# A change to a kernel

A Trainium2 kernel in raw Bass. Each change is traced through the code before it is run; then its result is given, and at the end why.

## The inputs

From the reference program:

~~~python
D_MODEL = 1024
BATCH = 1
SEQ = 1024
DEPTH = 1
GRID_W = 64
CTX_LEN = 256
EPS = 1e-6
ROPE_THETA = 10000.0
Q_BLOCK = 128
BRANCH_WIDTH = D_MODEL // 2
N_BRANCH = 3
DA_HEADS = 4
DA_V_DIM = BRANCH_WIDTH // DA_HEADS
DA_QK_DIM = DA_V_DIM // 2
POOL_WINDOWS = (2, 4, 8, 16)
POOL_GROUPS = 4
POOL_GROUP = BRANCH_WIDTH // POOL_GROUPS
WA_HEAD_DIM = 64
WA_HEADS = BRANCH_WIDTH // WA_HEAD_DIM
WA_KV_HEADS = 2
WA_GROUP = WA_HEADS // WA_KV_HEADS
WA_WINDOW = 128
WA_BLOCK = 128
D_FF = ((8 * D_MODEL + 3 * 256 - 1) // (3 * 256)) * 256
IN_SPLITS = (
    DA_HEADS * 2 * DA_QK_DIM,
    DA_HEADS * 2 * DA_QK_DIM,
    DA_HEADS * DA_V_DIM,
    BRANCH_WIDTH,
    WA_HEADS * WA_HEAD_DIM,
    WA_KV_HEADS * WA_HEAD_DIM,
    WA_KV_HEADS * WA_HEAD_DIM,
    N_BRANCH * D_MODEL,
)
kernel_name = 'hybrid_diffattn_pool_swa_adaln_block'
_drawn_inputs = setup_inputs
def setup_inputs(seed: int = 0) -> dict:
    key = jax.random.key(seed)
    ks = jax.random.split(key, 17)
    def nrm(k, shape, s):
        return jax.random.normal(k, shape, jnp.float32) * s
    return {
        'x': nrm(ks[0], (BATCH, SEQ, D_MODEL), 1.0),
        'c': nrm(ks[1], (BATCH, D_MODEL), 1.0),
        'ctx': nrm(ks[2], (BATCH, CTX_LEN, D_MODEL), 1.0),
        'c_ctx': nrm(ks[3], (D_MODEL,), 1.0),
        'w_ada': nrm(ks[4], (DEPTH, D_MODEL, 6 * D_MODEL), 0.5 * D_MODEL ** -0.5),
        'b_ada': nrm(ks[5], (DEPTH, 6 * D_MODEL), 0.02),
        'norm_g': 1.0 + nrm(ks[6], (DEPTH, 4, D_MODEL), 0.02),
        'w_in': nrm(ks[7], (DEPTH, D_MODEL, IN_WIDTH), D_MODEL ** -0.5),
        'da_lambda': nrm(ks[8], (DEPTH, 4, DA_QK_DIM), 0.1),
        'da_subln_g': 1.0 + nrm(ks[9], (DEPTH, DA_V_DIM), 0.02),
        'pool_w': nrm(ks[10], (DEPTH, POOL_GROUPS, POOL_GROUP, POOL_GROUP), POOL_GROUP ** -0.5),
        'pool_scale': 1.0 + nrm(ks[11], (DEPTH, BRANCH_WIDTH), 0.02),
        'wa_sink': nrm(ks[12], (DEPTH, WA_HEADS), 0.5),
        'w_branch': nrm(ks[13], (DEPTH, N_BRANCH, BRANCH_WIDTH, D_MODEL), BRANCH_WIDTH ** -0.5),
        'w_out': nrm(ks[14], (DEPTH, D_MODEL, D_MODEL), D_MODEL ** -0.5),
        'w_ffn_in': nrm(ks[15], (DEPTH, D_MODEL, 2 * D_FF), D_MODEL ** -0.5),
        'w_ffn_out': nrm(ks[16], (DEPTH, D_FF, D_MODEL), D_FF ** -0.5),
    }
def setup_inputs(seed=0):
    import zlib
    import numpy as np
    out = dict(_drawn_inputs(seed))
    spreads = {}
    factors = {'norm_g': 4.145, 'da_lambda': 5.024, 'da_subln_g': 8.0, 'pool_scale': 8.0, 'wa_sink': 8.0}
    for name, (base, spread) in spreads.items():
        noise = np.random.default_rng([zlib.crc32(name.encode()), seed]).standard_normal(out[name].shape)
        drawn = base * np.exp(spread * noise) if base else spread * noise
        out[name] = jnp.asarray(drawn.astype(out[name].dtype))
    for name, factor in factors.items():
        out[name] = (out[name] * factor).astype(out[name].dtype)
    return out
~~~

## The kernel

This version passes the check below. Parts that the changes do not touch are left out, as marked.

~~~python
import math
from contextlib import ExitStack
import numpy as np
import concourse.bass as bass
from concourse import mybir
F32 = mybir.dt.float32
F32R = mybir.dt.float32r
BF16 = mybir.dt.bfloat16
ALU = mybir.AluOpType
ACT = mybir.ActivationFunctionType
AX = mybir.AxisListType
P = 128
# ... lines 13 to 15 left out
TOK = SEQ + CTX
KC = D // P
TL = SEQ // P
TT = TOK // P
HALF = 512
NH = SEQ // HALF
GRID_W = 64
# ... lines 23 to 34 left out
FC = D_FF // P
# ... lines 36 to 40 left out
def parts_product(pe, out, stat, mov, first, last):
# ... lines 42 to 44 left out
    return pe.matmul(out, sl, mh, start=False, stop=last)
class Chain:
    def __init__(self, eng, sem, base=0):
        self.eng, self.sem, self.base, self.n = eng, sem, base, 0
    def did(self, ins):
        ins.then_inc(self.sem, 1)
        self.n += 1
    def settle(self):
        self.eng.wait_ge(self.sem, self.base + self.n)
    def link(self, ins):
        self.did(ins)
        self.settle()
def prepare(nc, sem, banks, io, keep):
# ... lines 58 to 60 left out
    UN = [(c, k) for c in range(3) for k in range(KC)]
    with ExitStack() as ctx:
        sb = lambda n, s, d=F32: ctx.enter_context(nc.sbuf_tensor(n, s, d))
        xt = sb("xt", [P, TT, D])
# ... lines 65 to 80 left out
        ss = sb("ss", [P, TT])
        rs = sb("rs", [P, TT])
# ... lines 83 to 87 left out
        turned, full_ready, hi_ready, dve = sem("pr_turned"), sem("pr_full"), sem("pr_hi"), sem("pr_dve")
# ... lines 89 to 113 left out
        def _(pe):
# ... lines 115 to 125 left out
            for u, (c, k) in enumerate(UN):
# ... lines 127 to 131 left out
                mm.then_inc(turned, 1)
        @block.scalar
        def _(act):
            act.wait_ge(small_in, 96)
            act.activation(econd[:], cond[:], ACT.Exp, scale=-1.0).then_inc(e_ready, 1)
            act.wait_ge(lam_dots, 1)
            act.activation(lamd[:, 2:4], lamd[:, 0:2], ACT.Exp).then_inc(lam_exp, 1)
            for t in range(TT):
# ... lines 140 to 148 left out
            for u, (c, k) in enumerate(UN):
                w = len(CH[c]) * P
                act.wait_ge(turned, u + 1)
# ... lines 152 to 154 left out
                act.activation(full[:, u % 4, 0:w], banks[u % 4][:, 0:w], ACT.Identity, scale=A[:, k, i:i + 1],
# ... lines 156 to 167 left out
        def _(v):
# ... lines 169 to 173 left out
            v.tensor_tensor(silu[:].rearrange("p k c -> p c k"), cond[:], econd[:], ALU.mult).then_inc(silu_ready, 1)
            ch.link(v.tensor_tensor(keep["silu_x"][:], cond[:, 0, :], econd[:, 0, :], ALU.mult))
            for i in range(2):
                ins = v.tensor_tensor_reduce(out=lamp[:, i, :], in0=lamv[:, 2 * i, :], in1=lamv[:, 2 * i + 1, :],
                                             scale=1.0, scalar=0.0, op0=ALU.mult, op1=ALU.add,
# ... lines 179 to 181 left out
            ch.did(v.scalar_tensor_tensor(out=neg_lam[:], in0=lamd[:, 3:4], scalar=-LAM_INIT, in1=lamd[:, 2:3],
                                          op0=ALU.add, op1=ALU.subtract))
            ch.link(v.tensor_scalar(sub_g[:], sub_g[:], 1.0 - LAM_INIT, None, ALU.mult))
            for c in range(3):
                a, b = CH[c][0], CH[c][-1] + 1
                v.wait_ge(sq_done, b)
                v.tensor_scalar(ss[:, a:b], ss[:, a:b], 1.0 / D, EPS, ALU.mult, ALU.add).then_inc(mean_ready, 1)
                v.wait_ge(rs_ready, c + 1)
                ch.link(v.reciprocal(rs[:, a:b], rs[:, a:b]))
                for t in CH[c]:
                    v.tensor_scalar(xt[:, t, :], xt[:, t, :], rs[:, t:t + 1], None, ALU.mult).then_inc(xn_ready, 1)
# ... lines 193 to 196 left out
            for i in range(2):
                ch.did(v.tensor_tensor(mod[:, :, i], banks[4][:, i:4 * KC:2], ada_b[:, 0:2 * KC], ALU.add))
            ch.settle()
            for i in range(2):
                v.scalar_tensor_tensor(out=A[:, :, i], in0=mod[:, KC:2 * KC, i], scalar=1.0, in1=norm_g[:, 0, :],
                                       op0=ALU.add, op1=ALU.mult).then_inc(ab_ready, 1)
# ... lines 203 to 208 left out
def project(nc, sem, banks, io, keep):
    h_hi, h_lo, ident = keep["h_hi"], keep["h_lo"], keep["ident"]
    with ExitStack() as ctx:
# ... lines 212 to 224 left out
        turned, st_ready, dve = sem("pj_turned"), sem("pj_st"), sem("pj_dve")
# ... lines 226 to 230 left out
        def tiles(kind):
            return TL if kind == "q" else TT
        LOOP_KINDS, LAST_KINDS = ("kv", "kv"), ("kv", "q")
        LAST = 2
        def item(it, j, t):
            return (it * 2 + j) * TT + t
        def uses(it, j, t):
            return (it * 2 + j) * (TT // 2) + t // 2
# ... lines 239 to 241 left out
        def _(sp):
            sp.dma_start(cosT[:], io["cosT"]).then_inc(table_in, 16)
            sp.dma_start(sinT[:], io["sinT"]).then_inc(table_in, 16)
            def turn(it, kinds, stacks, more):
                for j, kind in enumerate(kinds):
# ... lines 247 to 249 left out
                    for t in range(tiles(kind)):
                        col, units, has_v = content(kind, t)
# ... lines 252 to 267 left out
        def _(pe):
            def accumulate(it, j, t, kind):
                col, units, has_v = content(kind, t)
                bank = banks[(2 * j + t) % 4]
                pe.wait_ge(raw_ready, item(it, j, t) + 1)
                for k in range(KC):
                    if t == 0:
                        pe.wait_ge(w_lo_ready, it * 2 * KC + (j * KC + k + 1))
                    mm = parts_product(pe, bank[:, col:GW], (h_hi[:, k, t * P:(t + 1) * P], h_lo[:, k, t * P:(t + 1) * P]),
                                       (w_hi[j][:, k, col:GW], w_lo[j][:, k, col:GW]), k == 0, k == KC - 1)
                mm.then_inc(acc_done, 1)
            def turn_units(it, j, t, kind):
                col, units, has_v = content(kind, t)
# ... lines 281 to 285 left out
                mm.then_inc(turned, 1)
# ... lines 287 to 294 left out
            pe.sem_inc(turned, CR)
# ... lines 296 to 299 left out
        def _(act):
            def weight_hi(group, slot, k, landed):
                act.wait_ge(w_in[slot], landed)
                act.activation(w_hi[slot][:, k, :], w_raw[slot][:, k, :], ACT.Copy).then_inc(w_hi_ready, 1)
            def copy_units(it, j, t, kind):
                col, units, has_v = content(kind, t)
                act.wait_ge(turned, item(it, j, t) + 1 + CR)
# ... lines 307 to 309 left out
                ins = act.activation(st[t % 2][:, 0:n, :], banks[b][:, 0:n * P].rearrange("p (u n) -> p u n", n=P), ACT.Copy)
                if units > 4:
                    ins = act.activation(st[t % 2][:, 4:units, :],
                                         banks[b + 1][:, 0:(units - 4) * P].rearrange("p (u n) -> p u n", n=P), ACT.Copy)
                ins.then_inc(st_ready, 1)
            def turn(it, kinds, more):
                todo = [(j, t, kind) for j, kind in enumerate(kinds) for t in range(tiles(kind))]
                for i, (j, t, kind) in enumerate(todo):
                    col, units, has_v = content(kind, t)
# ... lines 319 to 321 left out
                    act.activation(raw[t % 2][:, col:GW], banks[(2 * j + t) % 4][:, col:GW], ACT.Copy).then_inc(raw_ready, 1)
# ... lines 323 to 328 left out
            act.sem_inc(raw_ready, 4)
            act.sem_inc(st_ready, CR)
            for s in range(2):
                act.sem_inc(st_out[s], 16)
                act.sem_inc(v_out[s], 16)
# ... lines 334 to 351 left out
        def _(v):
            def cut_tile(ch, it, j, t, kind):
                col, units, has_v = content(kind, t)
                src, c = raw[t % 2], cut[t % 2]
                v.wait_ge(raw_ready, item(it, j, t) + 1 + 4)
                v.wait_ge(turned, item(it, j, t) + 1)
                x = src[:, col:col + units * HD].rearrange("p (u d) -> p u d", d=HD)
                if t < TL:
# ... lines 360 to 362 left out
                    ch.did(v.tensor_tensor(rot[:, 0:units, :], x, cs, ALU.mult))
                    ch.did(v.tensor_tensor(swp[:, 0:units, 0:HD:2], x[:, :, 1:HD:2], sn[:, :, 0:HD:2], ALU.mult))
                    ch.link(v.tensor_tensor(swp[:, 0:units, 1:HD:2], x[:, :, 0:HD:2], sn[:, :, 1:HD:2], ALU.mult))
                    x = rot[:, 0:units, :]
                    ch.link(v.tensor_tensor(x, x, swp[:, 0:units, :], ALU.add))
                ch.did(v.tensor_copy(c[:, 0:units, 0, :], x))
                ch.settle()
                v.tensor_tensor(c[:, 0:units, 1, :], x, c[:, 0:units, 0, :].bitcast(F32), ALU.subtract)\
                 .then_inc(cut_ready, 1)
            OWN = 2 * (5 * TL + (TT - TL))
            v.sem_inc(cut_ready, CR)
            weight_lo(v, 0, 0)
            v.wait_ge(table_in, 32)
            def turn(it, kinds):
                ch = Chain(v, dve, it * OWN)
# ... lines 378 to 381 left out
            with v.Fori(0, LAST) as it:
                assert turn(it, LOOP_KINDS) == OWN
            turn(LAST, LAST_KINDS)
def wide_product(pe, outs, stat, movs, first, last):
# ... lines 386 to 389 left out
    for out, (mh, ml) in zip(outs, movs):
        mm = pe.matmul(out, sl, mh, start=False, stop=last)
    return mm
def features(nc, sem, banks, io, keep):
    h_hi, h_lo, psum = keep["h_hi"], keep["h_lo"], keep["psum"]
    silu_x, A2, B2, gate_row = keep["silu_x"], keep["A2"], keep["B2"], keep["gate_row"]
    G = len(POOL_WINDOWS)
    TILES = G + 3 * KC
# ... lines 398 to 402 left out
    with ExitStack() as ctx:
# ... lines 404 to 487 left out
        def _(pe):
# ... lines 489 to 506 left out
            pe.sem_inc(acc_done, 2)
# ... lines 508 to 531 left out
        def _(act):
            def weight_hi(f, slot, landed):
                act.wait_ge(w_in[slot], landed)
                act.wait_ge(acc_done, f + 1)
                act.activation(w_hi[slot][:], w_raw[slot][:], ACT.Copy).then_inc(w_hi_ready, 1)
            def gate(f, slot):
# ... lines 538 to 543 left out
                act.sem_inc(taken, 1)
            act.sem_inc(taken, 2)
            for n in range(NH):
                act.sem_inc(gst_out[n], 16)
# ... lines 548 to 550 left out
            act.activation(pw_hi[:], pw[:], ACT.Copy).then_inc(pw_ready, 1)
            act.wait_ge(upad_clear, 1)
            for g in range(G):
# ... lines 554 to 556 left out
                act.activation(upad[:, PAD:PAD + SEQ], psum[:, 2 * HALF * (g % 2):2 * HALF * (g % 2 + 1)],
                               ACT.Copy).then_inc(u_ready, 1)
                act.wait_ge(u_ready, g + 1)
                act.sem_inc(taken, 1)
# ... lines 561 to 574 left out
        def _(pool):
            pool.wait_ge(w_lo_ready, 2)
            with pool.Fori(1, TILES // 2) as it:
# ... lines 578 to 580 left out
        def _(v):
# ... lines 582 to 584 left out
            ch.did(v.memset(upad[:, 0:PAD], 0.0))
            ch.did(v.memset(upad[:, PAD + SEQ:], 0.0))
            ch.link(v.memset(ones[:], 1.0))
            v.sem_inc(upad_clear, 1)
            v.sem_inc(piece_used, 2)
            v.wait_ge(pw_ready, 1)
            v.tensor_tensor(pw_lo[:], pw[:], pw_hi[:].bitcast(F32), ALU.subtract).then_inc(pw_ready, 1)
            def branch(g):
# ... lines 593 to 595 left out
                v.tensor_scalar(yb[:], psum[:, 4 * HALF:6 * HALF], pscale[:, g:g + 1], None, ALU.mult).then_inc(yb_ready, 1)
            for g, w in enumerate(POOL_WINDOWS):
# ... lines 598 to 605 left out
                ch.link(v.tensor_tensor(other[:, 0:SEQ], src[:, PAD - w // 2:PAD - w // 2 + SEQ], inv, ALU.mult))
                ch.link(v.tensor_tensor(other[:, 0:SEQ], other[:, 0:SEQ], upad[:, PAD:PAD + SEQ], ALU.subtract))
                v.sem_inc(u_used, 1)
# ... lines 609 to 615 left out
            with v.Fori(0, A_TURNS) as it:
                own = Chain(v, dve, it * (4 * (KC - 1)) + n0)
                for q in range(4):
                    out = acc[:].rearrange("p (a n) -> p a n", n=AC)[:, it * 4 + q, :]
                    v.wait_ge(piece_in[q % 2], it * 32 + 16 * (q // 2) + 16)
                    own.link(v.tensor_scalar(out, piece[q % 2][:, 0, :], silu_x[:, 0:1], None, ALU.mult))
                    for k in range(1, KC):
                        ins = v.scalar_tensor_tensor(out=out, in0=piece[q % 2][:, k, :], scalar=silu_x[:, k:k + 1], in1=out,
                                                     op0=ALU.mult, op1=ALU.add)
# ... lines 625 to 629 left out
            v.sem_inc(ada_ready, 1)
# ... lines 631 to 633 left out
            v.sem_inc(row_used, 1)
            fin.did(v.tensor_copy(B2[:], m2[:, 0:KC]))
            fin.did(v.scalar_tensor_tensor(out=A2[:], in0=m2[:, KC:2 * KC], scalar=1.0, in1=ngT[:, 2, :], op0=ALU.add,
                                           op1=ALU.mult))
            for i in range(2):
# ... lines 639 to 642 left out
                v.tensor_tensor(out, out, grow, ALU.mult).then_inc(row_used, 1)
# ... lines 644 to 664 left out
def diff(nc, sem, banks, io, keep):
    psum, ident, neg_lam, o, ss = keep["psum"], keep["ident"], keep["neg_lam"], keep["o"], keep["o_ss"]
    TILES = 2 * TL
    LAG_TURN, LAG_AV = 2, 3
    COLS = [(0, HALF), (HALF, HALF), (2 * HALF, TOK - 2 * HALF)]
    with ExitStack() as ctx:
        sb = lambda n, s, d=F32: ctx.enter_context(nc.sbuf_tensor(n, s, d))
        heads = [keep["head0"], (sb("q_st1", [P, 2, SEQ], F32R), sb("k_st1", [P, 2, TOK], F32R), sb("k_sw1", [P, 2, TOK], F32R),
                                 sb("val1", [P, TT, P]))]
# ... lines 674 to 676 left out
        at = [sb(f"at{b}", [P, TT, P]) for b in range(2)]
# ... lines 678 to 681 left out
        rec = sb("rec", [P, 4, 2])
# ... lines 683 to 685 left out
        a_ready, av_done, o_ready, sq_done, dve = sem("da_a"), sem("da_av"), sem("da_o"), sem("da_sq"), sem("da_dve")
        turned, free = ([sem(f"da_{n}{b}") for b in range(2)] for n in ("turned", "free"))
        RING = ("last", "low", "high")
        KEYS = {"low": range(0, 4), "high": range(4, 8), "last": range(8, TT)}
        STEPS = TILES + LAG_AV
        USES = (3 * TILES + 2) // 2
        def slot(it, i, what):
            n = 3 * (i - LAG_TURN) + RING.index(what)
            return n % 2, it * USES + n // 2
        block = ctx.enter_context(nc.Block())
        @block.sync
        def _(sp):
            load_head(io, sp, 1, heads[1], head_in[1])
            for j in range(2):
                sp.wait_ge(av_done, TL * (j + 1))
                load_head(io, sp, 2 + j, heads[j], head_in[j])
            sp.wait_ge(av_done, TL * 3)
            load_window_qk(io, sp, 0, window_buffers(keep), keep["qk_in"])
        @block.tensor
        def _(pe):
            def use(it, i, what):
                b, used = slot(it, i, what)
                pe.wait_ge(free[b], used + 1)
                return b, banks[6 + b]
            def scores(it, i):
                j, t = i // TL, i % TL
                if t == 0:
                    pe.wait_ge(head_in[j], 80 * it + 80)
                for s in range(2):
                    pe.wait_ge(exp_done[s], it * TILES + i + 1)
                    q = q_st[j][:, s, t * P:(t + 1) * P]
                    for c, (c0, w) in enumerate(COLS):
                        out = banks[3 * s + c][:, 0:w]
                        pe.matmul(out, q, k_st[j][:, s, c0:c0 + w], start=True, stop=False)
                        mm = pe.matmul(out, q, k_sw[j][:, s, c0:c0 + w], start=False, stop=True)
                    mm.then_inc(sc_done[s], 1)
            def turn(it, t, i, what):
                b, bank = use(it, i, what)
                for n, k in enumerate(KEYS[what]):
                    mm = pe.transpose(bank[:, n * P:(n + 1) * P], a[t % 2][:, k * P:(k + 1) * P], ident[:])
                return b, mm
            def products(t, bank):
                for k in range(TT):
                    mm = pe.matmul(bank[:, 2 * P:3 * P], at[t % 2][:, k, :], val[t // TL][:, k, :], start=(k == 0), stop=(k == TT - 1))
                return mm
            with pe.Fori(0, 2) as it:
                for i in range(STEPS):
                    t = i - LAG_TURN
                    if i < TILES:
                        scores(it, i)
                    if t >= 0:
                        if t < TILES:
                            pe.wait_ge(a_ready, it * TILES + t + 3)
                            b, mm = turn(it, t, i, "last")
                        else:
                            b, bank = use(it, i, "last")
                        if t >= 1:
                            for what in ("low", "high"):
                                bb, used = slot(it, i - 1, what)
                                pe.wait_ge(free[bb], used + 2)
                            mm = products(t - 1, banks[6 + b])
                            mm.then_inc(av_done, 1)
                            pe.wait_ge(av_done, it * TILES + t)
                            pe.sem_inc(turned[b], 1)
                        else:
                            mm.then_inc(turned[b], 1)
                    if 0 <= t < TILES:
                        for what in ("low", "high"):
                            b, mm = turn(it, t, i, what)
                            mm.then_inc(turned[b], 1)
                pe.sem_inc(turned[slot(it, STEPS - 1, "low")[0]], 1)
        @block.scalar
        def _(act):
            def exp(it, i, s):
                N = it * TILES + i
                act.wait_ge(neg_ready[s], N + 1)
                act.wait_ge(sc_done[s], N + 1)
                act.wait_ge(a_ready, N + 1)
                act.activation(e[i % 2][s][:], psum[:, 3 * s * HALF:3 * s * HALF + TOK], ACT.Exp, scale=SCALE,
                               bias=neg_m[:, i % 2, s:s + 1], accum_out=sums[:, i % 2, s:s + 1]).then_inc(exp_done[s], 1)
            def copy_out(it, i, what):
                b, used = slot(it, i, what)
                act.wait_ge(turned[b], used + 1)
# ... lines 769 to 774 stand in the diff
                act.wait_ge(sq_done, it * TILES + t + 1)
                act.activation(junk[:], o[:, bass.ds(col, 1), :].rearrange("p a n -> p (a n)"), ACT.Square,
                               accum_out=ss[:, bass.ds(col, 1)]).then_inc(sq_done, 1)
            act.sem_inc(sq_done, 1)
            for s in range(2):
                act.sem_inc(exp_done[s], 1)
            with act.Fori(0, 2) as it:
# ... lines 782 to 793 stand in the diff
                v.wait_ge(sc_done[s], it * TILES + i + 1)
                ch.link(v.tensor_reduce(mx[:, s:s + 1], psum[:, 3 * s * HALF:3 * s * HALF + TOK], AX.X, ALU.max))
                v.tensor_scalar(neg_m[:, i % 2, s:s + 1], mx[:, s:s + 1], -SCALE, None, ALU.mult).then_inc(neg_ready[s], 1)
            def reciprocals(ch, it, i):
                for s in range(2):
                    v.wait_ge(exp_done[s], it * TILES + i + 2)
                ch.link(v.reciprocal(rec[:, i % 4, :], sums[:, i % 2, :]))
                ch.link(v.tensor_scalar(c1[:, i % 2:i % 2 + 1], rec[:, i % 4, 1:2], sums[:, i % 2, 0:1], neg_lam[:, 0:1],
                                        ALU.mult, ALU.mult))
            def combine(it, t):
                if t >= 2:
                    b, used = slot(it, t - 2 + LAG_TURN, "high")
# ... lines 806 to 841 stand in the diff
    o_da, ss, sub_g = keep["o"], keep["o_ss"], keep["sub_g"]
    UN = 2 * TL
    BAND = 3 * P
    KEYS = CTX + BAND
    GROUPS = DA_HEADS * TL // 4
    with ExitStack() as ctx:
        sb = lambda n, s, d=F32: ctx.enter_context(nc.sbuf_tensor(n, s, d))
        q_st, k_st, k_sw = window_buffers(keep)
        val = sb("wval", [P, TT, HD])
        e = [[sb(f"we{b}{s}", [P, KEYS]) for s in range(2)] for b in range(2)]
        pt = [sb(f"wpt{b}", [P, 2, KEYS // P, P]) for b in range(2)]
        o = [sb(f"wo{b}", [P, 2, HD]) for b in range(2)]
        ident_r, mask_r = sb("ident_r", [P, P], F32R), sb("mask_r", [P, BAND], F32R)
        mask = sb("mask", [P, BAND])
        sink, nsink = sb("sink", [P, WA_HEADS]), sb("nsink", [P, WA_HEADS])
        mx, neg_m, sums, es, rec = (sb("wmx", [P, 2]), sb("wneg_m", [P, 2, 2]), sb("wsums", [P, 2, 2]), sb("wes", [P, 2, 2]),
                                    sb("wrec", [P, 4, 2]))
        y_in = [sb(f"y_in{j}", [P, SEQ]) for j in range(2)]
        const_in, qk_in, v_in, y_landed = sem("wa_const_in"), keep["qk_in"], sem("wa_v_in"), [sem(f"wa_y_in{j}") for j in range(2)]
        const_ready, yb_hi_ready, yb_lo_ready = sem("wa_const"), sem("wa_yb_hi"), sem("wa_yb_lo")
        ss_ready, root_ready, da_ready, da_turned, ya_hi_ready, ya_lo_ready = (
            sem(f"wa_{n}") for n in ("ss", "root", "da", "da_turned", "ya_hi", "ya_lo"))
        sc_done, neg_ready, exp_done = ([sem(f"wa_{n}{s}") for s in range(2)] for n in ("sc", "neg", "exp"))
        es_in_ready, es_ready, o_ready, yc_hi_ready, dve = (sem(f"wa_{n}") for n in ("es_in", "es", "o", "yc_hi", "dve"))
        turned, free = ([sem(f"wa_{n}{b}") for b in range(4)] for n in ("turned", "free"))
        def tiles_of(u):
            blk = u // 2
            return [0, 1] + [2 + b for b in range(max(blk - 1, 0), min(blk + 2, TL))]
        def squares(u):
            todo = [(s, k) for s in range(2) for k in range(len(tiles_of(u)))]
            return [todo[n:n + 4] for n in range(0, len(todo), 4)]
        STEPS = UN + 3
        ring = {}
        for i in range(STEPS):
            if 0 <= i - 2 < UN:
                ring["av", i - 2, 0] = len(ring)
            if 0 <= i - 1 < UN:
                for part in range(len(squares(i - 1))):
                    ring["turn", i - 1, part] = len(ring)
            if 0 <= i - 3 < UN:
                ring["out", i - 3, 0] = len(ring)
        assert len(ring) % 4 == 0
        PER_BANK = len(ring) // 4
        def slot(kv, what, u, part=0):
            n = ring[what, u, part]
            return n % 4, kv * PER_BANK + n // 4
        block = ctx.enter_context(nc.Block())
        @block.sync
        def _(sp):
            def load_v(kv):
                v = io["vals"][DA_HEADS].rearrange("t p (g d) -> g p t d", g=WA_KV)[kv]
                sp.dma_start(val[:, 2:TT, :], v[:, 0:TL, :]).then_inc(v_in, 16)
                sp.dma_start(val[:, 0:2, :], v[:, TL:TT, :]).then_inc(v_in, 16)
            sp.dma_start(mask[:], io["mask"]).then_inc(const_in, 16)
            sp.dma_start(sink[:], io["wa_sink"].to_broadcast([P, WA_HEADS])).then_inc(const_in, 16)
            load_v(0)
            for j in range(2):
                sp.dma_start(keep["b_raw"][j][:], io["w_br"][j]).then_inc(keep["b_in"][j], 16)
            for n in range(BC):
                if n >= 2:
                    sp.wait_ge(yb_lo_ready, n - 1)
                sp.dma_start(y_in[n % 2][:], io["yb"][n]).then_inc(y_landed[n % 2], 16)
            for s in range(2):
                sp.wait_ge(sc_done[s], UN)
            load_window_qk(io, sp, 1, (q_st, k_st, k_sw), qk_in)
            b, used = slot(0, "av", UN - 1)
            sp.wait_ge(turned[b], used + 1)
            load_v(1)
        QK_DMAS, V_DMAS = 16 * (8 + WA_GROUP), 16 * 2
        @block.tensor
        def _(pe):
            def use(kv, what, u, part=0):
                b, used = slot(kv, what, u, part)
                pe.wait_ge(free[b], used + 1)
                return b, banks[4 + b]
            def scores(kv, u):
                blk, pair = u // 2, u % 2
                if u == 0:
                    pe.wait_ge(qk_in, QK_DMAS * kv + QK_DMAS)
                band = tiles_of(u)[2]
                width = (len(tiles_of(u)) - 2) * P
                for s in range(2):
# ... lines 924 to 927 left out
                    out, at = banks[2 * s + 1][:, 0:width], slice(band * P, band * P + width)
                    pe.matmul(out, q, k_st[:, at], start=True, stop=False)
                    pe.matmul(out, q, k_sw[:, at], start=False, stop=False)
# ... lines 931 to 933 left out
            def turn(kv, u):
                for s in range(2):
                    pe.wait_ge(exp_done[s], kv * UN + u + 2)
                for part, todo in enumerate(squares(u)):
# ... lines 938 to 940 left out
                    mm.then_inc(turned[b], 1)
            def products(kv, u):
                if u == 0:
                    pe.wait_ge(v_in, V_DMAS * kv + V_DMAS)
                for part in range(len(squares(u))):
                    b, used = slot(kv, "turn", u, part)
                    pe.wait_ge(free[b], used + 2)
# ... lines 948 to 953 left out
                mm.then_inc(turned[b], 1)
            def out(kv, u):
                pe.wait_ge(o_ready, kv * UN + u + 1)
                b, bank = use(kv, "out", u)
                pe.transpose(bank[:, 0:P], o[u % 2][:].rearrange("p s d -> p (s d)"), ident[:]).then_inc(turned[b], 1)
# ... lines 959 to 967 left out
            with pe.Fori(0, WA_KV) as kv:
                for i in range(STEPS):
# ... lines 970 to 978 left out
        def _(act):
            def exp(kv, u, s):
# ... lines 981 to 984 left out
                if u >= 2:
                    b, used = slot(kv, "turn", u - 2, len(squares(u - 2)) - 1)
                    act.wait_ge(turned[b], used + 1)
                act.activation(e[u % 2][s][:, 0:keys], psum[:, 2 * s * HALF + CTX:2 * s * HALF + CTX + keys], ACT.Exp, scale=SCALE,
# ... lines 989 to 992 left out
            def copy_out(kv, u):
                b, used = slot(kv, "turn", u, 0)
                act.wait_ge(turned[b], used + 1)
                act.activation(pt[u % 2][:, 0, 0:4, :], banks[4 + b].rearrange("p (k n) -> p k n", n=P), ACT.Copy)\
                   .then_inc(free[b], 1)
            def output_hi(kv, u):
                b, used = slot(kv, "out", u)
                act.wait_ge(turned[b], used + 1)
                dst = y_hi[2][:, bass.ds(kv * 2 + u % 2, 1), u // 2 * P:(u // 2 + 1) * P].rearrange("p a q -> p (a q)")
                act.activation(dst, banks[4 + b][:, 0:P], ACT.Copy).then_inc(yc_hi_ready, 1)
# ... lines 1003 to 1005 left out
            act.activation(mask_r[:], mask[:], ACT.Copy).then_inc(const_ready, 1)
            act.activation(ident_r[:], ident[:], ACT.Copy).then_inc(const_ready, 1)
            for s in range(2):
                act.sem_inc(exp_done[s], 1)
            for g in range(GROUPS):
                act.wait_ge(da_turned, g + 1)
                act.activation(y_hi[0][:, g // NH, g % NH * HALF:(g % NH + 1) * HALF], banks[g % 4], ACT.Copy,
                               scale=sub_g[:, 0:1]).then_inc(ya_hi_ready, 1)
            for n in range(BC):
                act.wait_ge(y_landed[n % 2], 16 * (n // 2 + 1))
                act.activation(y_hi[1][:, n, :], y_in[n % 2][:], ACT.Copy).then_inc(yb_hi_ready, 1)
            with act.Fori(0, WA_KV) as kv:
                for i in range(STEPS):
# ... lines 1019 to 1021 left out
                    if 0 <= i - 1 < UN:
                        copy_out(kv, i - 1)
# ... lines 1024 to 1034 left out
        def _(v):
            def maximum(ch, kv, u, s):
# ... lines 1037 to 1039 left out
                v.tensor_scalar(neg_m[:, u % 2, s:s + 1], mx[:, s:s + 1], -SCALE,
                                nsink[:, bass.ds(kv * WA_GROUP + 2 * (u % 2) + s, 1)], ALU.mult, ALU.min)\
                 .then_inc(neg_ready[s], 1)
            def sinks(kv, u):
                for s in range(2):
                    v.wait_ge(neg_ready[s], kv * UN + u + 1)
                v.tensor_tensor(es[:, u % 2, :], neg_m[:, u % 2, :], sink[:, bass.ds(kv * WA_GROUP + 2 * (u % 2), 2)], ALU.add)\
                 .then_inc(es_in_ready, 1)
            def reciprocals(ch, kv, u):
# ... lines 1049 to 1052 left out
                ch.link(v.reciprocal(rec[:, u % 4, :], sums[:, u % 2, :]))
            def output(kv, u):
                b, used = slot(kv, "av", u)
                v.wait_ge(turned[b], used + 1)
                v.tensor_tensor(o[u % 2][:], banks[4 + b][:, 0:P].rearrange("p (s d) -> p s d", s=2),
                                rec[:, u % 4, :].unsqueeze(2).to_broadcast([P, 2, HD]), ALU.mult).then_inc(o_ready, 1)
                v.wait_ge(o_ready, kv * UN + u + 1)
                v.sem_inc(free[b], 1)
            def copy_out(kv, u, part):
                b, used = slot(kv, "turn", u, part)
                v.wait_ge(turned[b], used + 1)
                for n0, s, k0, cnt in split_runs(squares(u)[part]):
                    ins = v.tensor_copy(pt[u % 2][:, s, k0:k0 + cnt, :],
                                        banks[4 + b][:, n0 * P:(n0 + cnt) * P].rearrange("p (k n) -> p k n", n=P))
                ins.then_inc(free[b], 1)
            def output_lo(kv, u):
                b, used = slot(kv, "out", u)
                v.wait_ge(yc_hi_ready, kv * UN + u + 1)
                at = (slice(None), bass.ds(kv * 2 + u % 2, 1), slice(u // 2 * P, (u // 2 + 1) * P))
                v.tensor_tensor(y_lo[2][at].rearrange("p a q -> p (a q)"), banks[4 + b][:, 0:P],
                                y_hi[2][at].rearrange("p a q -> p (a q)").bitcast(F32), ALU.subtract).then_inc(free[b], 1)
            def normalise(g):
                out = o_da[:, 4 * g:4 * g + 4, :]
                v.tensor_tensor(out, out, ss[:, 4 * g:4 * g + 4].unsqueeze(2).to_broadcast([P, 4, P]), ALU.mult)\
                 .then_inc(da_ready, 1)
            ch = Chain(v, dve)
            v.tensor_scalar(ss[:], ss[:], 1.0 / DA_V, EPS, ALU.mult, ALU.add).then_inc(ss_ready, 1)
# ... lines 1080 to 1083 left out
            for g in range(GROUPS):
                v.wait_ge(ya_hi_ready, g + 1)
                at = (slice(None), g // NH, slice(g % NH * HALF, (g % NH + 1) * HALF))
                v.scalar_tensor_tensor(out=y_lo[0][at], in0=banks[g % 4], scalar=sub_g[:, 0:1], in1=y_hi[0][at].bitcast(F32),
                                       op0=ALU.mult, op1=ALU.subtract).then_inc(ya_lo_ready, 1)
# ... lines 1089 to 1091 left out
            ch.link(v.tensor_scalar(nsink[:], sink[:], -1.0, None, ALU.mult))
            for b in range(4):
                v.sem_inc(free[b], 1)
            OWN = 4 * UN
            with v.Fori(0, WA_KV) as kv:
                ch = Chain(v, dve, kv * OWN + 2)
                for i in range(STEPS):
# ... lines 1099 to 1104 left out
                    if 0 <= i - 1 < UN:
                        for part in range(1, len(squares(i - 1))):
                            copy_out(kv, i - 1, part)
# ... lines 1108 to 1111 left out
                assert ch.n == OWN
# ... lines 1113 to 1120 left out
def merge(nc, sem, banks, io, keep):
# ... lines 1122 to 1124 left out
    with ExitStack() as ctx:
# ... lines 1126 to 1166 left out
        def _(act):
            with act.Fori(0, TURNS) as it:
                for j in range(2):
                    act.wait_ge(w_in[j], it * 16 + 16)
                    act.wait_ge(acc_done, (it * 2 + j) * 3 + 1)
                    act.activation(w_hi[j][:], w_raw[j][:], ACT.Copy).then_inc(w_hi_ready, 1)
# ... lines 1173 to 1182 left out
        def _(v):
            v.sem_inc(taken, 4)
            v.sem_inc(acc_done, 7)
            for j in range(2):
                weight_lo(v, j, j)
            OWN = 4
            with v.Fori(0, TURNS // 2) as it:
                ch = Chain(v, dve, it * OWN)
                for q in range(4):
# ... lines 1192 to 1194 left out
                    for i in range(3):
                        r = (3 * q + i) % 4
                        v.wait_ge(acc_done, t * 3 + i + 8)
                        ins = v.tensor_tensor(out if i == 0 else tmp[:], psum[:, 2 * r * HALF:2 * (r + 1) * HALF],
                                              g[q % 2][:, i, :], ALU.mult)
# ... lines 1200 to 1206 left out
                assert ch.n == OWN
def residual(nc, sem, banks, io, keep):
    psum, ident, m, h_hi, h_lo = keep["psum"], keep["ident"], keep["m"], keep["h2_hi"], keep["h2_lo"]
    A2, B2, row = keep["A2"], keep["B2"], keep["gate_row"]
    with ExitStack() as ctx:
# ... lines 1212 to 1222 left out
        x_ready, xn_ready, turned, full_ready, h_ready, dve = (sem(f"rs_{n}") for n in ("x", "xn", "turned", "full", "h", "dve"))
# ... lines 1224 to 1245 left out
        def _(pe):
            def turn(t):
# ... lines 1248 to 1253 left out
                mm.then_inc(turned, 1)
# ... lines 1255 to 1270 left out
        def _(act):
            def cut_m(t):
                if t >= 2:
                    act.wait_ge(acc_done, t - 1)
                act.activation(m_hi[t % 2][:], m[:, :, t * P:(t + 1) * P], ACT.Copy).then_inc(m_hi_ready, 1)
            cut_m(0)
            for k in range(KC):
                act.wait_ge(w_in[k % 2], 16 * (k // 2 + 1))
                act.activation(w_hi[:, k, :], w_raw[k % 2][:], ACT.Copy).then_inc(w_hi_ready, 1)
            cut_m(1)
            for t in range(TL):
# ... lines 1282 to 1295 left out
                act.wait_ge(turned, t + 1)
                if t:
                    act.wait_ge(h_ready, t)
                for k in range(KC):
                    act.activation(full[:, k, :], banks[4 + 2 * (t % 2) + k // 4][:, (k % 4) * P:(k % 4 + 1) * P],
                                   ACT.Identity, scale=A2[:, k:k + 1], bias=B2[:, k:k + 1]).then_inc(full_ready, 1)
# ... lines 1302 to 1311 left out
        def _(v):
# ... lines 1313 to 1318 left out
            for t in range(TL):
# ... lines 1320 to 1322 left out
                v.tensor_scalar(ss[:, t % 2, 0:1], ss[:, t % 2, 0:1], 1.0 / D, EPS, ALU.mult, ALU.add).then_inc(mean_ready, 1)
                v.wait_ge(root_ready, 2 * t + 1)
                ch.link(v.reciprocal(root(0), root(0)))
                if t:
                    v.wait_ge(turned, t)
                ch.link(v.scalar_tensor_tensor(out=xn[:], in0=acc, scalar=root(0), in1=row[:], op0=ALU.mult, op1=ALU.mult))
                v.sem_inc(taken, 1)
# ... lines 1330 to 1332 left out
                v.tensor_scalar(ss[:, t % 2, 1:2], ss[:, t % 2, 1:2], 1.0 / D, EPS, ALU.mult, ALU.add).then_inc(mean_ready, 1)
# ... lines 1334 to 1336 left out
                v.tensor_scalar(xn[:], x[t % 2][:], root(1), None, ALU.mult).then_inc(xn_ready, 1)
                v.wait_ge(full_ready, KC * (t + 1))
                at = (slice(None), slice(None), slice(t * P, (t + 1) * P))
                ch.link(v.tensor_copy(h_hi[at], full[:]))
                v.tensor_tensor(h_lo[at], full[:], h_hi[at].bitcast(F32), ALU.subtract).then_inc(h_ready, 1)
def ffn_in(nc, sem, banks, io, keep):
# ... lines 1343 to 1345 left out
    with ExitStack() as ctx:
# ... lines 1347 to 1378 left out
        def _(act):
            def weight_hi(b, slot, landed):
                act.wait_ge(w_in[slot], landed)
                act.wait_ge(acc_done, b + 1)
                act.activation(w_hi[slot][:], w_raw[slot], ACT.Copy).then_inc(w_hi_ready, 1)
# ... lines 1384 to 1409 left out
        def _(v):
            v.sem_inc(f_ready, 4)
            v.sem_inc(acc_done, 2)
            for j in range(2):
                weight_lo(v, j, j)
            with v.Fori(0, TURNS) as it:
                for b in range(1, DEPTH, 2):
                    v.wait_ge(acc_done, it * DEPTH + b + 3)
                    for n in range(NH):
                        v.wait_ge(silu_ready, it * DEPTH + b + n)
                        v.tensor_tensor(f[:, it * 2 + b // 2, n * HALF:(n + 1) * HALF], banks[2 * b + n], act_g[n][:],
                                        ALU.mult).then_inc(f_ready, 1)
def ffn_out(nc, sem, banks, io, keep):
# ... lines 1423 to 1425 left out
    STEPS = NH * FC
    HEAD = (2, 3)
    LOOP = (FC - 4 - HEAD[0]) // BUFS, (FC - 4 - HEAD[1]) // BUFS
    with ExitStack() as ctx:
# ... lines 1430 to 1491 left out
        def _(pe):
# ... lines 1493 to 1499 left out
            def step(c, k, q):
# ... lines 1501 to 1505 left out
                if q == FC - 2:
# ... lines 1507 to 1512 left out
                    pe.sem_inc(acc_k, 2)
# ... lines 1514 to 1521 left out
        def _(act):
            def cut(c, k, q):
# ... lines 1524 to 1527 left out
                act.activation(w_hi[j][:], w_raw[S % 2][:], ACT.Copy).then_inc(w_hi_ready, 1)
                act.activation(f_hi[j][:], f[:, k, c * HALF:(c + 1) * HALF], ACT.Copy).then_inc(f_hi_ready, 1)
# ... lines 1530 to 1539 left out
            act.sem_inc(acc_k, BUFS)
# ... lines 1541 to 1556 left out
        def _(v):
# ... lines 1558 to 1563 left out
            def scale(c):
                v.wait_ge(row_in, 16)
                for t in range(T):
# ... lines 1567 to 1569 left out
                    v.tensor_scalar(one, one, 1.0 / D, EPS, ALU.mult, ALU.add).then_inc(mean_ready, 1)
# ... lines 1571 to 1574 left out
                    v.scalar_tensor_tensor(out=y[t][:], in0=psum[:, 2 * t * HALF:2 * (t + 1) * HALF], scalar=one, in1=row[:],
                                           op0=ALU.mult, op1=ALU.mult).then_inc(y_ready, 1)
            halves(v, cut, scale)
def tables():
# ... lines 1579 to 1581 left out
    col = np.tile(np.arange(GRID_W, dtype=f), rows)
    n_freq = HD // 4
    inv = (f(ROPE_THETA) ** (-np.arange(n_freq, dtype=f) / f(n_freq))).astype(f)
    ang = np.concatenate([row[:, None] * inv, col[:, None] * inv], axis=-1).astype(f)
# ... lines 1586 to 1621 left out
SCRATCH = {"stacks_da": [DA_HEADS, 4, P, TOK], "stacks_wa": [10, P, TOK], "vals": [DA_HEADS + 1, TT, P, P],
           "gates": [3, KC, P, SEQ], "yb": [BC, P, SEQ], "x_mid": [TL, P, D], "late_row": [1, D]}
def program(nc, io, upto=99):
    with ExitStack() as ctx:
# ... lines 1626 to 1632 left out
        banks = [psum[:, i * HALF:(i + 1) * HALF] for i in range(8)]
# ... lines 1634 to 1637 left out
        with ExitStack() as first:
# ... lines 1639 to 1649 left out
            keep["head0"] = [tensor(attention, n, shape, d, "right") for n, shape, d in
                             (("q_st0", [P, 2, SEQ], F32R), ("k_st0", [P, 2, TOK], F32R), ("k_sw0", [P, 2, TOK], F32R),
                              ("val0", [P, TT, P], F32))]
# ... lines 1653 to 1702 left out
~~~

## The check

Each version is built for the chip and then run in the instruction-level simulator with its race detector on. The run must end, and the outputs must be finite and agree with the reference within bounds. A version can fail by a data race, a semaphore race, a deadlock, NaN or inf, wrong values, a read of memory that it has not written, or a refusal by the build. The simulator fills memory that was never written with NaN and refuses most reads of bytes that still belong to an earlier tile.

## Change 1, to the kernel above

~~~diff
--- before.py
+++ after.py
@@ -769,6 +769,19 @@
                 tiles, t = KEYS[what], i - LAG_TURN
                 act.activation(at[t % 2][:, tiles[0]:tiles[-1] + 1, :],
                                banks[6 + b].rearrange("p (k n) -> p k n", n=P), ACT.Copy).then_inc(free[b], 1)
+            def copy_last(it, i):
+                b, used = slot(it, i, "last")
+                t = i - LAG_TURN
+                act.wait_ge(turned[b], used + 1)
+                if t >= 1:
+                    act.activation(o[:, bass.ds(it * TILES + (t - 1), 1), :].rearrange("p a n -> p (a n)"),
+                                   banks[6 + b][:, 2 * P:3 * P], ACT.Copy, scale=rec[:, (t - 1) % 4, 0:1]).then_inc(o_ready, 1)
+                if t < TILES:
+                    act.activation(at[t % 2][:, 8:TT, :], banks[6 + b][:, 0:2 * P].rearrange("p (k n) -> p k n", n=P), ACT.Copy)\
+                       .then_inc(free[b], 1)
+                else:
+                    act.wait_ge(o_ready, it * TILES + t)
+                    act.sem_inc(free[b], 1)
             def square(it, t):
                 col = it * TILES + t
                 act.wait_ge(o_ready, it * TILES + t + 1)
@@ -782,12 +795,16 @@
                 for i in range(STEPS):
                     if i < TILES:
                         exp(it, i, 0)
+                    if i >= LAG_TURN:
+                        copy_last(it, i)
+                    if i < TILES:
                         exp(it, i, 1)
                     if LAG_TURN <= i < TILES + LAG_TURN:
                         copy_out(it, i, "low")
                         copy_out(it, i, "high")
                     if i >= LAG_AV:
                         square(it, i - LAG_AV)
+                act.sem_inc(free[slot(it, STEPS - 1, "low")[0]], 1)
         @block.vector
         def _(v):
             def maximum(ch, it, i, s):
@@ -806,36 +823,20 @@
                     v.wait_ge(turned[b], used + 1)
                 v.scalar_tensor_tensor(out=a[t % 2][:], in0=e[t % 2][1][:], scalar=c1[:, t % 2:t % 2 + 1],
                                        in1=e[t % 2][0][:], op0=ALU.mult, op1=ALU.add).then_inc(a_ready, 1)
-            def copy_out(ch, it, i):
-                b, used = slot(it, i, "last")
-                t = i - LAG_TURN
-                v.wait_ge(turned[b], used + 1)
-                if t < TILES:
-                    ch.did(v.tensor_copy(at[t % 2][:, 8:TT, :], banks[6 + b][:, 0:2 * P].rearrange("p (k n) -> p k n", n=P)))
-                if t >= 1:
-                    col = it * TILES + (t - 1)
-                    out = o[:, bass.ds(col, 1), :].rearrange("p a n -> p (a n)")
-                    v.tensor_scalar(out, banks[6 + b][:, 2 * P:3 * P], rec[:, (t - 1) % 4, 0:1], None, ALU.mult).then_inc(o_ready, 1)
-                    v.wait_ge(o_ready, it * TILES + t)
-                ch.settle()
-                v.sem_inc(free[b], 1)
             for b in range(2):
                 v.sem_inc(free[b], 1)
             v.sem_inc(a_ready, 2)
-            OWN = 5 * TILES
+            OWN = 4 * TILES
             with v.Fori(0, 2) as it:
                 ch = Chain(v, dve, it * OWN)
                 for i in range(STEPS):
                     if i < TILES:
                         maximum(ch, it, i, 0)
                         maximum(ch, it, i, 1)
-                    if i >= LAG_TURN:
-                        copy_out(ch, it, i)
                     if 1 <= i < TILES + 1:
                         combine(it, i - 1)
                     if i < TILES:
                         reciprocals(ch, it, i)
-                v.sem_inc(free[slot(it, STEPS - 1, "low")[0]], 1)
                 assert ch.n == OWN
 def window(nc, sem, banks, io, keep):
     psum, ident, y_hi, y_lo = keep["psum"], keep["ident"], keep["y_hi"], keep["y_lo"]
~~~

### Trace

1. The diff, hunk by hunk.
 - Hunk 1 adds `copy_last` on ScalarE. It waits `turned[b]`, reads `banks[6 + b]` and `rec`, writes `o` and `at[t % 2][:, 8:TT, :]`, and increments `o_ready` and `free[b]`.
 - Hunk 2 calls `copy_last(it, i)` between the two `exp` calls and moves the closing `sem_inc` of `free` to ScalarE.
 - Hunk 3 removes the VectorE `copy_out` with its waits on `turned` and `o_ready` and its `ch.settle()`. It sets `OWN = 4 * TILES` and drops VectorE's closing increment.

2. Ring numbers. TL = 8, TT = 10, TILES = 16, STEPS = 19, USES = 25. `slot` gives n = 3(i-2) for last, +1 low, +2 high.
 - i=2: last n=0 bank 0, low n=1 bank 1, high n=2 bank 0.
 - i=10: last n=24 bank 0, used 12.
 - i=17: n=45 (bank 1), 46 (bank 0), 47 (bank 1).
 - i=18: last n=48 bank 0; dummy low n=49 bank 1.
 
 Each bank gets 25 increments of `free` per turn, plus VectorE's initial 1. At it=1, i=2, PE waits for `free[0]` >= 26, which is 1 + 25. The counts hold.

3. Chain count on VectorE. `maximum` links once and runs twice per tile; `reciprocals` links twice. That makes 4 per tile and 64 per turn, as `assert ch.n == OWN` demands. The dropped `ch.did` was the fifth. The bases 0 and 64 follow.

4. Operand legality. ScalarE reads PSUM and writes SBUF. A `[P, 1]` pointer scale is an allowed ACTIVATE operand (the Trainium skill, "ScalarE: Activation LUTs"). `ACT.Copy` with `scale=sub_g[:, 0:1]` has the same form. The source `[:, 0:2 * P]` becomes [P, 2, 128], matching `at[..][:, 8:10, :]`. The `o` slice is 128 wide, as is `2 * P:3 * P`.

5. Is `rec` written before ScalarE reads it? At t the read is slot (t-1)%4. `ch.link(v.reciprocal(rec[:, i % 4, :], ...))` completes before VectorE goes on, and combine(t-1) follows it in the next step. PE waits `a_ready` >= it*16+t+3, counting the initial 2, hence through combine(t). Then come the transposes and `turned[b]`, on which ScalarE waits. For t=16 PE waited one step earlier for combine(15). The read is ordered.

6. Can VectorE overwrite `rec` too early, now that the reader is on another engine? Slot i%4 was last filled at tile i-4 and is read by ScalarE at step i-1. In that step `square(it, i-4)` waits `o_ready` >= it*16+i-3, exactly the increment of that `o` copy. Only then does ScalarE issue exp(i, 0). `reciprocals(i)` waits both `exp_done[s]` >= it*16+i+2, which is exp(i). For i=4, rec[0] is read at step 3, square(0) waits `o_ready` >= 1, exp(4) follows, then the write. At the turn boundary rec[3] (tile 15) is read at step 18, and the next write follows exp of the next turn. The distance of four slots suffices.

7. Does `free[b]` cover both reads of the bank? The `o` activation comes first and the `at` activation carries the increment. The Trainium skill's PSUM page calls ScalarE's queue strict FIFO, and its semaphore updates attached to an engine instruction fire on completion. The increment on the second, later activation therefore stands after the first read. For t=16 there is no second copy: `act.wait_ge(o_ready, it * TILES + t)` waits for 16 or 32 before `act.sem_inc(free[b], 1)`. VectorE no longer touches banks 6 and 7, so no VectorE/ScalarE collision remains there.

8. `at` hazards. products(t-1) at step i waits `free` used+2 for low and high of step i-1. High shares its bank with last (n and n+2), and its use needs the free of last, so the 8:10 part is complete too. In reverse, ScalarE overwrites at[t%2] after `turned[b]` of step t+2; for t>=1 this follows `pe.wait_ge(av_done, it * TILES + t)`, later than products(t-2), the previous reader. At t=0 of turn 1, products(14) and (15) precede on PE and were waited for through `av_done`.

9. Waits lost with the VectorE block: does one protect `a`? combine(t) rewrites a[t%2], which PE transposed as tile t-2 at step t. For t>=2 combine waits `turned` of high at step t, the last transpose of that tile. For t=0 and 1 in turn 1 that branch does not run, and VectorE no longer waits at step 18. However, maximum(1, 0, s) waits `sc_done[s]` >= 17, incremented by a matmul after every transpose of turn 0; the TensorE page states matmuls complete in program order. The old contents are done with.

10. Other buffers after that loss. `neg_m[i%2]` was read by exp(i-2), and reciprocals(i-1) already waited for exp(i-1). `sums[i%2]` is rewritten by exp(i), which waits `a_ready` >= N+1, so combine(i-2) is done, after both reads by reciprocals(i-2). `c1` stays on VectorE. Nothing there hung on the removed waits.

11. Deadlock at the new position. copy_last(i) stands before exp(i, 1). It needs PE's scores(i), which need exp(i-1) for both s; combine(i-2), run in VectorE step i-1, which needs PE's high of step i-2; and ScalarE copies of step i-1. None needs exp(i, 0) or exp(i, 1).
 - i=2: scores(2) need exp(1); turn(0) needs `a_ready` >= 3, which combine(0) in VectorE step 1 gives.
 - i=10: products(7) need the copies of step 9, already issued by ScalarE.
 - i=18: products(15) need the copies of step 17.
 
 PE's high then waits on copy_last's free, which ScalarE reaches without it. No cycle forms.

12. Could the closing `act.sem_inc(free[1], 1)` overtake the increment of high at step 17 (n=47)? At step 18 ScalarE waited `turned[0]`, and PE raised it only after waiting free of low and high of step 17. Both increments had landed, so the counts cannot be swapped. The t=16 increment on bank 0 is covered by the same pair. VectorE's initial increment is met before any ScalarE increment, since `turned` comes only after it.

13. `o_ready` now has one incrementer, ScalarE, once per t from 1 to 16 per turn. `square` waits t+1, and all printed waiters sit on ScalarE. `o` and `ss` are read later by `window`, after this block; `ss` was already ScalarE's output. Values are unchanged: product times rec index 0.

14. Forecast: no fault is met. The riskiest new access is ScalarE's read of `rec[:, (t - 1) % 4, 0:1]` against VectorE's rewrite, closed by `act.wait_ge(o_ready, it * TILES + t + 1)` in `square` before exp(i), for which `reciprocals` waits. The version is expected to pass.

Verdict before the run: it passes the check (chance of passing: 91 in 100).

### Result

The version passed the check.

## Why change 1 passed

A near version failed with a semaphore race:

~~~text
SemaphoreRace: PE (I-5440) waits for semaphore $185 da_free1 >= 22, which can be met by Activation (I-5990) (incremented it to 22) and also by DVE (I-6525) (incremented it to 23): on hardware the wait may pass after either.
~~~

From that version to this one:

~~~diff
--- before.py
+++ after.py
@@ -805,4 +805,5 @@
                     if i >= LAG_AV:
                         square(it, i - LAG_AV)
+                act.sem_inc(free[slot(it, STEPS - 1, "low")[0]], 1)
         @block.vector
         def _(v):
@@ -837,5 +838,4 @@
                     if i < TILES:
                         reciprocals(ch, it, i)
-                v.sem_inc(free[slot(it, STEPS - 1, "low")[0]], 1)
                 assert ch.n == OWN
 def window(nc, sem, banks, io, keep):
~~~

The fragile place is the closing increment of `free[1]`, the dummy n = 49. In the near version VectorE still ran `v.sem_inc(free[slot(it, STEPS - 1, "low")[0]], 1)`, although its ring copies had moved to ScalarE. After `combine(it, 15)`, which waits only for `turned[1]` of step 15's high (n = 41), nothing held VectorE until the rings had drained.

In the first turn, PE's `da_free1 >= 22` is meant for the 21st ScalarE increment, the copy of n = 41, after the initial 1. Both `pe.wait_ge(free[bb], used + 2)` at step 16 and `use` for n = 43 ask for 22. VectorE's early increment could supply it: the message names Activation and DVE. Which of the two waits I-5440 is remains unnamed.

Here the increment follows ScalarE's `copy_last` at step 18, whose `act.wait_ge(turned[b], used + 1)` is met only after PE has seen `free` of low and high of step 17. So it comes after all real increments of the turn. In the original kernel VectorE's own `copy_out` had that same wait ahead of its increment. The deciding rule fits the message: an increment that a wait does not count, but that can meet it in place of one that it counts, must be ordered after that wait or after the increments that the wait counts.

On a chip. No chip run of this version is shown, and a pass in the simulator leaves that open.

The trace in hindsight. The forecast was right. Step 12 decided it: it asked whether the closing increment could overtake high of step 17 (n = 47) and closed that with PE's waits on `free` before `turned[0]` is raised. Step 2's 25 increments per bank per turn recount correctly, as do the 64 chain links of step 3. The pass settles the doubts about `rec` reuse, the new copy position and the closing increment for the simulator only; none rests on left-out lines.

To carry over. When ring-buffer copies move to another engine, check that any bare closing `sem_inc` on the same semaphore is still ordered, for each wait that does not count it, after that wait or after the increments that the wait counts; the removed copies may have carried the wait that gave this order.
